# A change to a kernel

A Trainium2 kernel in Tile for eight cores. Each change is traced through the code before it is run; then its result is given, and at the end why.

## The inputs

From the reference program:

~~~python
D_MODEL = 2048
BATCH = 1
SEQ = 256
DEPTH = 2
N_A_LAYERS = DEPTH // 2
N_B_LAYERS = DEPTH - N_A_LAYERS
SSM_GROUP = 16
SSM_GROUPS = D_MODEL // SSM_GROUP
SSM_STATE = 64
SCAN_CHUNK = 128
HEAD_DIM = 128
N_HEADS = D_MODEL // HEAD_DIM
DILATION_CFG = ((128, 1), (512, 4), (2048, 16))
N_GROUPS = len(DILATION_CFG)
ATTN_BLOCK = 128
D_FF = -(-8 * D_MODEL // (3 * 256)) * 256
EPS = 1e-6
kernel_name = 'yoco_s5_dilated_window_hybrid'
_drawn_inputs = setup_float32
def setup_float32(seed: int = 0) -> dict:
    key = jax.random.key(0)
    ks = jax.random.split(key, 24)
    f32 = jnp.float32
    d = D_MODEL
    qkv_w = N_HEADS * HEAD_DIM
    nrm = lambda k, shape, scale: jax.random.normal(k, shape, f32) * scale
    n_idx = jnp.arange(SSM_STATE, dtype=f32)
    x = jax.random.normal(ks[0], (BATCH, SEQ, d), f32)
    mix_norm = 1.0 + nrm(ks[1], (DEPTH, d), 0.02)
    ffn_norm = 1.0 + nrm(ks[2], (DEPTH, d), 0.02)
    ssm_a_re = -0.5 + nrm(ks[3], (N_A_LAYERS, SSM_GROUPS, SSM_STATE), 0.01)
    ssm_a_im = math.pi * n_idx + nrm(ks[4], (N_A_LAYERS, SSM_GROUPS, SSM_STATE), 0.01)
    ssm_log_dt = jax.random.uniform(ks[5], (N_A_LAYERS, SSM_GROUPS), f32, math.log(1e-3), math.log(1e-1))
    ssm_b_re = nrm(ks[6], (N_A_LAYERS, SSM_GROUPS, SSM_STATE, SSM_GROUP), SSM_GROUP ** -0.5)
    ssm_b_im = nrm(ks[7], (N_A_LAYERS, SSM_GROUPS, SSM_STATE, SSM_GROUP), SSM_GROUP ** -0.5)
    ssm_c_re = nrm(ks[8], (N_A_LAYERS, SSM_GROUPS, SSM_GROUP, SSM_STATE), SSM_STATE ** -0.5)
    ssm_c_im = nrm(ks[9], (N_A_LAYERS, SSM_GROUPS, SSM_GROUP, SSM_STATE), SSM_STATE ** -0.5)
    ssm_d = nrm(ks[10], (N_A_LAYERS, d), 1.0)
    w_glu = nrm(ks[11], (N_A_LAYERS, d, 2 * d), d ** -0.5)
    kv_norm = 1.0 + nrm(ks[12], (d,), 0.02)
    w_kv = nrm(ks[13], (d, 2 * qkv_w), d ** -0.5)
    k_norm = 1.0 + nrm(ks[14], (HEAD_DIM,), 0.02)
    w_q = nrm(ks[15], (N_B_LAYERS, d, N_GROUPS * qkv_w), d ** -0.5)
    q_norm = 1.0 + nrm(ks[16], (N_B_LAYERS, N_GROUPS, HEAD_DIM), 0.02)
    w_o = nrm(ks[17], (N_B_LAYERS, qkv_w, d), qkv_w ** -0.5)
    w_gate_up = nrm(ks[18], (DEPTH, d, 2 * D_FF), d ** -0.5)
    w_down = nrm(ks[19], (DEPTH, D_FF, d), D_FF ** -0.5)
    return {'x': x, 'mix_norm': mix_norm, 'ffn_norm': ffn_norm,
            'ssm_a_re': ssm_a_re, 'ssm_a_im': ssm_a_im, 'ssm_log_dt': ssm_log_dt,
            'ssm_b_re': ssm_b_re, 'ssm_b_im': ssm_b_im, 'ssm_c_re': ssm_c_re, 'ssm_c_im': ssm_c_im,
            'ssm_d': ssm_d, 'w_glu': w_glu, 'kv_norm': kv_norm, 'w_kv': w_kv, 'k_norm': k_norm,
            'w_q': w_q, 'q_norm': q_norm, 'w_o': w_o, 'w_gate_up': w_gate_up, 'w_down': w_down}
def setup_float32(seed=0):
    import zlib
    import numpy as np
    out = dict(_drawn_inputs(seed))
    spreads = {}
    factors = {'mix_norm': 5.224,
     'ffn_norm': 2.847,
     'ssm_a_re': 8.0,
     'kv_norm': 6.842,
     'k_norm': 8.0,
     'q_norm': 8.0}
    for name, (base, spread) in spreads.items():
        noise = np.random.default_rng([zlib.crc32(name.encode()), seed]).standard_normal(out[name].shape)
        drawn = base * np.exp(spread * noise) if base else spread * noise
        out[name] = jnp.asarray(drawn.astype(out[name].dtype))
    for name, factor in factors.items():
        out[name] = (out[name] * factor).astype(out[name].dtype)
    return out
def setup_inputs():
    return {k: jnp.asarray(v).astype(jnp.bfloat16) for k, v in setup_float32(0).items()}
~~~

## The kernel

This version passes the check below. Parts that the changes do not touch are left out, as marked.

~~~python
import math
from contextlib import ExitStack
import ml_dtypes
import numpy as np
import concourse.bass as bass
from concourse import mybir
F32 = mybir.dt.float32
BF16 = mybir.dt.bfloat16
F16 = mybir.dt.float16
ACT = mybir.ActivationFunctionType
ALU = mybir.AluOpType
AX = mybir.AxisListType
# ... lines 13 to 20 left out
MAGIC = 12582912.0
# ... lines 22 to 48 left out
def _consts():
    p = np.arange(128)
    ident = np.eye(128)
    sel = (p[:, None] % 8 == p[None] % 8).astype(float)
    e16 = (p[:, None] // 8 == np.arange(16)[None]).astype(float)
# ... lines 54 to 56 left out
    c32 = np.repeat(np.arange(1, 33)[None], 128, 0)
    early = np.concatenate([ident, sel, e16, m16, ones, kc, c32], 1)
# ... lines 59 to 70 left out
def kernel(tc, ins, outs):
    nc = tc.nc
    V, A, P, T, S = nc.vector, nc.scalar, nc.gpsimd, nc.tensor, nc.sync
    out = outs[0]
    es = ExitStack()
    with es:
# ... lines 77 to 83 left out
        def tptile(name, dt=F32):
            return ps.tile([128, 512], dt, name=name, tag="tp", bufs=2)
        I32 = mybir.dt.int32
        def rsqrt(dst, x, n, lazy=False):
            y = work.tile([128, n], F32, name=f"rq_y{n}", bufs=4)
            a = work.tile([128, n], F32, name=f"rq_a{n}", bufs=4)
            xh = work.tile([128, n], F32, name=f"rq_x{n}", bufs=4)
            g = 0.703952253
            ops = [
                lambda: V.tensor_scalar(a[:].bitcast(I32), x.bitcast(I32), 1, None, ALU.logical_shift_right),
                lambda: V.tensor_scalar(xh[:], x, 0.5 * g ** 3, None, ALU.mult),
                lambda: V.tensor_scalar(y[:].bitcast(I32), a[:].bitcast(I32), -1, 0x5F1FFFF9, ALU.mult, ALU.add),
            ]
            for xs, c, d in ((x, -2.38924456, y[:]), (xh[:], -1.5 * g, dst)):
                if n == 1:
                    ops.append(lambda xs=xs: V.scalar_tensor_tensor(a[:], y[:], xs, y[:], ALU.mult, ALU.mult))
                else:
                    ops.append(lambda xs=xs: V.tensor_tensor(a[:], y[:], xs, ALU.mult))
                    ops.append(lambda: V.tensor_tensor(a[:], a[:], y[:], ALU.mult))
                ops.append(lambda c=c, d=d: V.scalar_tensor_tensor(d, a[:], c, y[:], ALU.add, ALU.mult))
            if lazy:
                return ops
            for f in ops:
                f()
        early_np, late_np = _consts()
        early_d = nc.inline_tensor(early_np, name="c_early")
        late_d = nc.inline_tensor(late_np, name="c_late")
        slope_d = nc.inline_tensor(_slopes(), name="c_slope")
        s5 = ExitStack()
        s5p = s5.enter_context(tc.tile_pool(name="s5p", bufs=1))
        ldt_in = s5p.tile([128, 16], BF16, name="ldt_in")
        are = s5p.tile([128, 8], BF16, name="are")
# ... lines 116 to 122 stand in the diff
        rows = misc.tile([16, 128], BF16, name="rows")
        A.preload_act_table_set("exp_and_others")
        S.dma_start(out=ldt_in[:], in_=ins["ssm_log_dt"][0:1, :].to_broadcast([128, 16]))
        S.dma_start(out=are[:], in_=ins["ssm_a_re"][0].rearrange("(a b) p -> (b p) a", b=2))
        S.dma_start(out=cst[:], in_=early_d[:, :])
        S.dma_start(out=xres_b[:], in_=ins["x"][0].rearrange("(a p) d -> p a d", p=128))
        S.dma_start(out=aim[:], in_=ins["ssm_a_im"][0].rearrange("(a b) p -> (b p) a", b=2))
        pid = S.partition_id()
        for ri, nm in enumerate(("re", "im")):
            P.dma_start(out=ct[:, ri], in_=ins["ssm_c_" + nm][0].rearrange("g h p -> h g p"))
        for g2 in range(2):
# ... lines 134 to 140 stand in the diff
        m16 = cst[:, 272:400]
        ones1 = cst[:, 400:401]
        kc = cst[:, 401:419]
        c32 = cst[:, 419:451]
        hold_on = [None]
        sticky = [True]
        recent = []
        def hold(inst):
            hold_on[0] = inst
        def sync_on(inst, dep):
            tc.add_manual_dep(inst.ins, dep.ins.name, mybir.DependencyInfo(mybir.DependencyClass.Sync, mybir.DependencyReason.DATA), reason="pace")
        def wload(dst, src, depth=0):
            inst = S.dma_start(out=dst, in_=src)
            if hold_on[0] is not None:
                sync_on(inst, hold_on[0])
                if not sticky[0]:
                    hold_on[0] = None
            if depth and len(recent) >= depth:
                sync_on(inst, recent[-depth])
            recent.append(inst)
            return inst
        GQ = 4
        def gu_tiles(l):
            return [[wpool.tile([128, GQ, 2, CHUNKS[c][1]], BF16, name=f"wgu{c}{q}", tag=f"wgu{c}{q}") for q in range(NK // GQ)] for c in range(2)]
        def load_gu_part(ws, l, c, qs, depth=0, js=(0, 1)):
            c0, cn, _ = CHUNKS[c]
            for q in qs:
                for j in js:
                    wload(ws[c][q][:, :, j],
                          ins["w_gate_up"][l, q * GQ * 128:(q + 1) * GQ * 128, bass.ds(pid * FFC + (j * FF + c0), cn)].rearrange("(k p) n -> p k n", p=128), depth)
        def load_gu(l):
            ws = gu_tiles(l)
            for c in range(2):
                load_gu_part(ws, l, c, range(4), 3)
# ... lines 175 to 177 left out
        def load_dn(ws, l, part, depth=0):
            wd = [ins["w_down"][l, r * FFC:(r + 1) * FFC, :] for r in range(8)]
            if part == 0:
                todo = []
                for r, w in enumerate(ws):
# ... lines 183 to 186 left out
            else:
                todo = [lambda r=r, w=w: wload(w[:], wd[r][320:704].rearrange("(j p) n -> p j n", p=128), depth) for r, w in enumerate(ws)]
            for f in todo:
                f()
        rows_loads = [
            lambda: S.dma_start(out=rows[0:4, :], in_=ins["mix_norm"].rearrange("l (k p) -> (l k) p", p=128)),
            lambda: S.dma_start(out=rows[4:6, :], in_=ins["kv_norm"].rearrange("(k p) -> k p", p=128)),
            lambda: S.dma_start(out=rows[6:8, :], in_=ins["ssm_d"][0].rearrange("(k p) -> k p", p=128)),
            lambda: S.dma_start(out=rows[8:12, :], in_=ins["ffn_norm"].rearrange("l (k p) -> (l k) p", p=128)),
            lambda: S.dma_start(out=rows[12:13, :], in_=ins["k_norm"].rearrange("(k p) -> k p", p=128)),
            lambda: S.dma_start(out=rows[13:16, :], in_=ins["q_norm"][0]),
        ]
        wglu = wpool.tile([128, NK, 2, 256], BF16, name="wglu", tag="wglu")
        for q in range(4):
            for j in range(2):
                wload(wglu[:, 4 * q:4 * q + 4, j],
                      ins["w_glu"][0, q * 512:(q + 1) * 512, bass.ds(pid * 256 + j * 2048, 256)].rearrange("(k p) n -> p k n", p=128))
# ... lines 204 to 206 left out
        load_gu_part(wgu1, 0, 0, range(4))
        load_gu_part(wgu1, 0, 1, (0,), js=(0,))
# ... lines 209 to 217 left out
        def send(dst, src, view=None):
            sem = cc.sems[sem_i[0]]
            sem_i[0] += 1
            n = cc.remote_dma_broadcast_einops(dst[:].bitcast(view) if view else dst[:], src.bitcast(view) if view else src, remote_sem=sem, repeat="R p f -> S p R f")
# ... lines 222 to 224 left out
        NP = 18
        ET = mybir.EngineType
        sched = tc.manual_schedule(engines={ET.DVE, ET.Activation, ET.Pool, ET.PE})
        sched.__enter__()
        hpi = s5p.tile([128, 1], F32, name="hpi")
        P.memset(hpi[:], math.pi / 2)
        St = [s5p.tile([128, 2, 8, 32], F16, name=f"St{h}") for h in range(2)]
        bm = s5p.tile([128, 2, 8, 2, 16], BF16, name="bm")
        P.memset(bm[:], 0.0)
        P.memset(St[0][:], 0.0)
        P.memset(St[1][:], 0.0)
        dt8 = s5p.tile([128, 8], F32, name="dt8")
        for b in range(2):
            A.activation(dt8[64 * b:64 * b + 64], ldt_in[64 * b:64 * b + 64].rearrange("p (a b) -> p b a", b=2)[:, b], ACT.Exp)
        for ri, nm in enumerate(("re", "im")):
            A.dma_start(out=bt[:, ri], in_=ins["ssm_b_" + nm][0].rearrange("(a b) p h -> (b p) a h", b=2))
        rate = s5p.tile([128, 2, 8], F32, name="rate")
        V.scalar_tensor_tensor(rate[:, 0], are[:], -1e-4, dt8[:], ALU.min, ALU.mult)
        V.scalar_tensor_tensor(rate[:, 1], aim[:], INV_2PI, dt8[:], ALU.mult, ALU.mult)
        lrli = s5p.tile([128, 2, 8], F32, name="lrli")
        P.tensor_scalar(lrli[:, 0], are[:], -1e-4, None, ALU.min)
        P.tensor_copy(lrli[:, 1], aim[:])
        ssq = s5p.tile([128, 2], F32, name="ssq")
        junk = s5p.tile([128, 2, 256], BF16, name="junk")
        for h in range(2):
            A.activation(junk[:, h], xres_b[:, h], ACT.Square, accum_out=ssq[:, h:h + 1])
        bk = lambda a: a.unsqueeze(2).to_broadcast([128, NP, 8])
        bg_ = lambda a: a.unsqueeze(1).to_broadcast([128, NP, 8])
        a0 = s5p.tile([128, NP, 8], F32, name="a0")
        a1 = s5p.tile([128, NP, 8], F32, name="a1")
        arg = s5p.tile([128, 2, NP, 8], F32, name="arg")
        mk = s5p.tile([128, NP, 8], F32, name="mk")
        V.tensor_tensor(mk[:], bk(kc), bg_(rate[:, 0]), ALU.mult)
        mag = s5p.tile([128, NP, 8], F32, name="mag")
# ... lines 259 to 264 stand in the diff
        send(ssT, ssq[:])
        trig = s5p.tile([128, 2, NP, 8], F32, name="trig")
        A.activation(trig[:, 0], arg[:, 0], ACT.Sin, scale=SIN_SCALE)
        A.activation(trig[:, 1], arg[:, 1], ACT.Sin, scale=-SIN_SCALE, bias=hpi[:])
        bg = s5p.tile([128, 2, 8, 16], F16, name="bg")
# ... lines 270 to 277 stand in the diff
                T.matmul(w[:, 0:451], lhsT=ident, rhs=cst[:], start=True, stop=True)
        den = s5p.tile([128, 4, 8], F32, name="den")
        P.tensor_tensor(den[:, 0], lrli[:, 0], lrli[:, 0], ALU.mult)
        P.tensor_tensor(den[:, 1], lrli[:, 1], lrli[:, 1], ALU.mult)
        P.tensor_tensor(den[:, 2], den[:, 0], den[:, 1], ALU.add)
# ... lines 283 to 291 stand in the diff
                o = (ri * 8 + gp) * 16
                T.matmul(c_ps[:, o:o + 16], lhsT=ct[:, ri, 2 * gp:2 * gp + 2, :].rearrange("h b p -> h (b p)"), rhs=ident[0:16, 0:16], start=True, stop=True)
# ... lines 294 to 318 stand in the diff
            lambda: V.tensor_reduce(r[:], ssT[:].rearrange("p r s -> p s r"), AX.X, ALU.add),
            lambda: V.tensor_scalar(r[:], r[:], 1.0 / D, EPS, ALU.mult, ALU.add),
        ] + rsqrt(rq[:], r[:], 2, lazy=True)
        def nxt(n=1):
            for _ in range(n):
                if steps:
                    steps.pop(0)()
        pgm(0)
        nxt()
        pgm(1)
        nxt()
# ... lines 330 to 357 stand in the diff
        m2 = s5p.tile([128, 2, 9, 8], F32, name="m2")
        ilb = lambda i: il[:, i].unsqueeze(1).unsqueeze(1).to_broadcast([128, 2, 9, 8])
        P.tensor_tensor(m1[:], dl[:], ilb(0), ALU.mult)
        P.tensor_tensor(m2[:], dl[:], ilb(1), ALU.mult)
# ... lines 362 to 367 stand in the diff
            for q in range(2):
                if ri == 1 and q == 1:
                    for h in range(2):
# ... lines 371 to 380 stand in the diff
        A.activation(rot[:, 0], rarg[:, 0], ACT.Sin, scale=SIN_SCALE)
        rsin, rcos = rot[:, 0], rot[:, 1]
        U = s5p.tile([128, 16, 32], F16, name="U")
        R = s5p.tile([128, 32], F32, name="R")
        V.tensor_copy(R[:], R_ps[:, 0:32])
        V.tensor_tensor(U[:], u_ps[:].rearrange("p (g c) -> p g c", c=32), R[:].unsqueeze(1).to_broadcast([128, 16, 32]), ALU.mult)
        v_ps = mmtile("v_ps")
        for ri in range(2):
            for gp in range(8):
                for g2 in range(2):
                    o = (ri * 8 + gp) * 32
                    T.matmul(v_ps[64 * g2:64 * g2 + 64, o:o + 32], lhsT=G[:, ri, gp, 64 * g2:64 * g2 + 64], rhs=U[:, 2 * gp + g2], start=True, stop=True)
        warm(5)
        vv = s5p.tile([128, 2, 8, 32], F16, name="vv")
        for h in range(2):
            A.copy(vv[:, :, :, 16 * h:16 * h + 16], v_ps[:].rearrange("p (a g c) -> p a g c", a=2, g=8)[:, :, :, 16 * h:16 * h + 16])
        A.copy(bm[0:64, :, :, 0], bg[0:64])
        A.copy(bm[64:128, :, :, 1], bg[64:128])
        for h in range(2):
            A.activation(dgr[:, h], ident, ACT.Copy, scale=rq[:, h:h + 1])
        uc_ps = [mmtile(f"uc_ps{h}") for h in range(2)]
        uc = s5p.tile([128, 2, 2, 128], F16, name="uc")
        for h in range(2):
            for t in range(2):
                T.matmul(uc_ps[h][:, t * 128:(t + 1) * 128], lhsT=xres_b[:, h, t * 128:(t + 1) * 128], rhs=dgr[:, h], start=True, stop=True)
            A.copy(uc[:, h].rearrange("p t k -> p (t k)"), uc_ps[h][:, 0:256])
        rows_ps = tptile("rows_ps")
        T.matmul(rows_ps[:, 0:16], lhsT=rows[:, :], rhs=ident[0:16, 0:16], start=True, stop=True)
        par = misc.tile([128, 18], F32, name="par")
        A.copy(par[:, 0:16], rows_ps[:, 0:16])
        A.preload_act_table_set("gelu_apprx_tanh_and_others")
        warm(3)
        sw = lambda a, h: a[:, :, 16 * h:16 * h + 16].unsqueeze(1).to_broadcast([128, 2, 8, 16])
        W = [s5p.tile([128, 2, 8, 16], F16, name=f"W{h}") for h in range(2)]
        Z = [s5p.tile([128, 2, 8, 16], F16, name=f"Z{h}") for h in range(2)]
        t1 = [s5p.tile([128, 2, 8, 16], F16, name=f"t1{h}") for h in range(2)]
        t2 = [s5p.tile([128, 2, 8, 16], F16, name=f"t2{h}") for h in range(2)]
        cz = s5p.tile([128, 2, 8], F32, name="cz")
        def rotate_in(h, between=lambda: None):
            vh = vv[:, :, :, 16 * h:16 * h + 16]
            V.tensor_tensor(t1[h][:], vh, sw(rcos, h), ALU.mult)
            V.tensor_tensor(t2[h][:], vh, sw(rsin, h), ALU.mult)
            between()
            V.tensor_tensor(W[h][:, 0], t1[h][:, 0], t2[h][:, 1], ALU.add)
            V.tensor_tensor(W[h][:, 1], t1[h][:, 1], t2[h][:, 0], ALU.subtract)
        def scan(h):
            V.tensor_tensor_scan(fl(Z[h]), fl(rho), fl(W[h]), 0.0, ALU.mult, ALU.add)
        def rotate_out(h):
            V.tensor_tensor(t1[h][:], Z[h][:], sw(rcos, h), ALU.mult)
# ... lines 430 to 446 stand in the diff
        diagd = s5p.tile([128, 2, 128], F16, name="diagd")
        for t in range(2):
            P.tensor_scalar(diagd[:, t], ident, par[:, 16 + t:17 + t], YS, ALU.mult, ALU.mult)
        ffn_g = par[:, 8:12]
        gkq = misc.tile([128, 3], F32, name="gkq")
        P.tensor_scalar(gkq[:], par[:, 13:16], par[:, 12:13], None, ALU.mult)
        P.tensor_copy(St[1][:, :, :, 0], St[0][:, :, :, 16])
# ... lines 454 to 463 stand in the diff
        def make_bd(t, eng):
            eng.tensor_tensor(
                BD[:, t], ksb[:, t].unsqueeze(2).to_broadcast([128, 8, 8, 16]),
                m16.rearrange("p (a b) -> p a b", b=16).unsqueeze(1).to_broadcast([128, 8, 8, 16]), ALU.mult)
        make_bd(0, V)
        make_bd(1, V)
        y_ps, y2 = [None, None], [None, None]
        def intra(h):
            y_ps[h] = mmtile(f"y_ps{h}")
            yv = y_ps[h][:, 0:256].rearrange("p (t c s) -> p t c s", t=2, s=8)
            for t in range(2):
                T.matmul(y_ps[h][:, t * 128:(t + 1) * 128], lhsT=diagd[:, t], rhs=uc[:, h, t], start=(t == 0), stop=False, skip_group_check=True)
            for t in range(2):
                uv = uc[:, h, t].rearrange("p (c s) -> p c s", s=8)
                for k in range(8):
                    T.matmul(yv[:, t, :, k:8], lhsT=BD[:, t, k].rearrange("p a b -> p (a b)"), rhs=uv[:, :, 0:8 - k], start=False, stop=False, skip_group_check=True)
        def carry_out(h, evac):
            y2_ps = [tptile(f"y2_ps{h}{g2}") for g2 in range(2)]
# ... lines 482 to 492 stand in the diff
                dst = y2[h][:, :, :, g2].rearrange("p t a h -> p a h t")
                evac[g2](dst, src)
        gpay = [work.tile([128, 2, 128], F16, name=f"gpay{h}", tag=f"gpay{h}", bufs=1) for h in range(2)]
        def finish(h):
            yv = y_ps[h][:, 0:256].rearrange("p (t c s) -> p t c s", t=2, s=8)
            for t in range(2):
                for jh in range(2):
                    jj = 2 * t + jh
                    for s in range(8):
                        T.matmul(
                            yv[64 * jh:64 * jh + 64, t, :, s],
                            lhsT=y2[h][:, s].rearrange("p a b h -> p (a b h)"),
                            rhs=ident[:, 32 * jj:32 * jj + 16], start=False, stop=(s == 7 and jh == 1 and t == 1), skip_group_check=True)
            act = A.activation(gpay[h][:].rearrange("p t k -> p (t k)"), y_ps[h][:, 0:256], ACT.Gelu_apprx_tanh, scale=1.0 / YS)
            send(gT[h], gpay[h][:].rearrange("p t k -> p (t k)"))
            hold(act)
            if h == 0:
                load_gu_part(wgu1, 0, 1, (0,), js=(1,))
            load_gu_part(wgu1, 0, 1, (1 + h,))
        carry_out(0, (A.copy, A.copy))
        intra(0)
        finish(0)
        intra(1)
        warm(2)
        rotate_in(1)
        V.tensor_tensor(W[1][:, :, :, 0], W[1][:, :, :, 0], cz[:], ALU.add)
        scan(1)
        rotate_out(1)
        carry_out(1, (V.tensor_copy, A.copy))
        warm(2)
        finish(1)
        send(nrmT, par[:, 2:6])
# ... lines 525 to 537 left out
        late = es.enter_context(tc.tile_pool(name="late", bufs=1, reuse_waits="tile"))
# ... lines 539 to 542 left out
        def emit(mms, inserts=None):
            inserts = inserts or {}
            first = None
            for i, m in enumerate(mms):
                if i in inserts:
                    inserts[i]()
                inst = m()
                first = first or inst
            return first
# ... lines 552 to 558 left out
        def exit_b(st, dst, gcols, between=lambda: None):
            xb, pay, rest = st
            tps = [tptile("xtp"), mmtile("xtp1")]
            for k in range(2):
                T.matmul(tps[k][:, 0:128], lhsT=xb[:, k * 128:(k + 1) * 128], rhs=ident, start=True, stop=True)
            if gcols is None:
                A.copy(pay[:, 0:128], tps[0][:, 0:128])
# ... lines 566 to 573 left out
        def row_mean(src):
            t = work.tile([128, 1], F32, name="rs_t", bufs=4)
            V.tensor_reduce(t[:], src[:, :, 256:258].bitcast(F32), AX.XY, ALU.add)
            V.tensor_scalar(t[:], t[:], 1.0 / D, EPS, ALU.mult, ALU.add)
# ... lines 578 to 584 left out
        def glu_mm(h):
            pt_ = [mmtile("glu_a"), mmtile("glu_g")]
            return pt_, [
                lambda k=k, j=j: T.matmul(pt_[j][:, 0:256], lhsT=tok(gT[h], k), rhs=wglu[:, k, j], start=(k == 0), stop=(k == NK - 1))
# ... lines 589 to 593 left out
        def glu_post(h, pt_, th):
            V.scalar_tensor_tensor(th[:], th[:], 1.0, pt_[0][:, 0:256], ALU.add, ALU.mult)
            return exit_a(lambda o: V.scalar_tensor_tensor(o, th[:], 0.5, xres_b[:, h], ALU.mult, ALU.add), X1[:, h])
        def gu_mm(xT, ws, ci):
# ... lines 598 to 600 left out
            for k in range(NK):
                for j, p in enumerate((pg, pu)):
                    ms.append(lambda k=k, j=j, p=p: T.matmul(
                        p[:, 0:cn], lhsT=tok(xT, k), rhs=ws[ci][k // GQ][:, k % GQ, j], start=(k == 0), stop=(k == NK - 1)))
            return (pg, pu), ms
        def gu_post_a(ps_, rr, ci):
# ... lines 607 to 612 left out
            if ci == 0:
                A.copy(hb[:, 320:384], hb[:, 256:320])
            return hb
        def gu_post_t(hb, ci):
# ... lines 617 to 619 left out
            for j, (o, n) in enumerate(tiles):
                T.matmul(tp[0:n, j * 128:(j + 1) * 128], lhsT=hb[:, o - c0:o - c0 + n], rhs=ident, start=True, stop=True)
# ... lines 622 to 628 left out
        def dn_mm(wdn, hd, c0=0, cn=256):
# ... lines 630 to 632 left out
            for i, (ci, r_, j) in enumerate(order):
                ms.append(lambda i=i, ci=ci, r_=r_, j=j: T.matmul(
                    acc[:, 0:cn], lhsT=hd[ci][:, r_, j * 128:(j + 1) * 128], rhs=wdn[ci][r_][:, j, c0:c0 + cn], start=(i == 0), stop=(i == len(order) - 1)))
            return acc, ms
        pA, ms = glu_mm(0)
        th = {}
        emit(ms, {16: lambda: th.update(a=glu_gate(pA))})
        sA = glu_post(0, pA, th["a"])
        pB, ms = glu_mm(1)
        emit(ms, {9: lambda: hold(exit_b(sA, x1T[0], ffn_g[:, 0:2])), 16: lambda: th.update(b=glu_gate(pB))})
        load_gu_part(wgu1, 0, 1, (3,))
# ... lines 644 to 648 left out
        pa, ms = gu_mm(x1T[0], wgu1, 0)
        emit(ms, {9: lambda: exit_b(sB, x1T[1], ffn_g[:, 0:2])})
        wkv = wpool.tile([128, NK, 2, 256], BF16, name="wkv", tag="wglu")
        for q in range(4):
            for j in range(2):
                wload(wkv[:, 4 * q:4 * q + 4, j],
                      ins["w_kv"][q * 512:(q + 1) * 512, bass.ds(pid * 256 + j * 2048, 256)].rearrange("(k p) n -> p k n", p=128), 4)
        lc = comm.tile([128, 4, 256], BF16, name="lc", tag="x1T0")
        S.dma_start(out=lc[:], in_=late_d[:, :].rearrange("p (a b) -> p a b", a=4))
        sl6 = late.tile([128, 6], F32, name="sl6")
        S.dma_start(out=sl6[:], in_=slope_d[bass.ds(pid, 1), :].to_broadcast([128, 6]))
        wq = late.tile([128, NK, 3, 256], BF16, name="wq")
        def load_wq(qs, depth=0):
            for q in qs:
                for j in range(3):
                    wload(wq[:, 4 * q:4 * q + 4, j],
                          ins["w_q"][0, q * 512:(q + 1) * 512, bass.ds(pid * 256 + j * 2048, 256)].rearrange("(k p) n -> p k n", p=128), depth)
# ... lines 666 to 678 left out
        pa, ms = gu_mm(x1T[0], wgu1, 1)
        emit(ms, {12: lambda: gu_post_b(h0, 0, hT[0][0])})
        h1 = gu_post_a(pa, rA, 1)
        rB = row_scale(x1T[1])
        pa, ms = gu_mm(x1T[1], wgu1, 0)
        emit(ms, {12: lambda: gu_post_b(h1, 1, hT[0][1])})
        h2 = gu_post_a(pa, rB, 0)
        pa, ms = gu_mm(x1T[1], wgu1, 1)
        def mid():
            gu_post_b(h2, 0, hT[1][0])
            scale_kv(range(0, 8))
        emit(ms, {12: mid})
        h3 = gu_post_a(pa, rB, 1)
        pair_up(hT[0])
        acc, ms = dn_mm(wdn1, hT[0])
        def mid():
            gu_post_b(h3, 1, hT[1][1])
            scale_kv(range(8, 16))
        emit(ms, {16: mid})
        sA = exit_a(lambda o: V.tensor_tensor(o, acc[:, 0:256], X1[:, 0], ALU.add), X2[:, 0])
        pair_up(hT[1])
        acc_b, ms = dn_mm(wdn1, hT[1])
        nsl6 = late.tile([128, 6], F32, name="nsl6")
        bias = hcomm.tile([128, 6, 256], F32, name="bias", tag="hT00")
        def make_bias():
            V.tensor_scalar(nsl6[:], sl6[:], -1.0, None, ALU.mult)
            for i in range(6):
                V.scalar_tensor_tensor(bias[:, i], lc[:, 0], nsl6[:, i:i + 1], lc[:, 1 + i % 3], ALU.mult, ALU.add)
        def mid():
            hold(exit_b(sA, x2T[0], None))
            make_bias()
        emit(ms, {10: mid})
        wo = late.tile([128, NK, 256], BF16, name="wo")
        for q in range(4):
            wload(wo[:, 4 * q:4 * q + 4], ins["w_o"][0, q * 512:(q + 1) * 512, :].rearrange("(k p) n -> p k n", p=128), 3)
        wgu2 = gu_tiles(1)
        load_gu_part(wgu2, 1, 0, (0, 1), 3)
        sB = exit_a(lambda o: V.tensor_tensor(o, acc_b[:, 0:256], X1[:, 1], ALU.add), X2[:, 1])
# ... lines 717 to 719 left out
        P.memset(epsc[:], EPS)
        qlog = late.tile([128, 1], F32, name="qlog")
        P.memset(qlog[:], math.log(256 * 128.0 ** -0.5))
        def scales(h, t):
# ... lines 724 to 726 left out
            V.tensor_scalar(sc[:, 2:3], sc[:, 0:1], -0.5, qlog[:], ALU.mult, ALU.add)
# ... lines 728 to 734 left out
        def kv_mm(h):
            pk = mmtile("pk")
            return pk, [
                lambda k=k: T.matmul(pk[:], lhsT=tok(x2T[h], k), rhs=wkv[:, k].rearrange("p a b -> p (a b)").bitcast(F16), start=(k == 0), stop=(k == NK - 1))
# ... lines 739 to 752 left out
        def kv_post_b(h, kb):
            for hd in range(2):
                tp = tptile(f"ktp{hd}")
                T.matmul(tp[:, 0:128], lhsT=kb[:, hd * 128:(hd + 1) * 128], rhs=ident, start=True, stop=True)
# ... lines 757 to 762 left out
        def q_mm(h, hd):
            pq = mmtile("pq")
            ms = []
            for k0 in (0, 8, 12):
                for g in range(3):
                    for k in range(k0, (8, 12, 16)[(k0 > 0) + (k0 > 8)]):
                        ms.append(lambda g=g, k=k: T.matmul(
# ... lines 770 to 778 left out
        def norms_mm(h, hd, q_, sq, sc):
            sq_ps = tptile("sq_ps")
            for g in range(3):
                T.matmul(sq_ps[:, g:g + 1], lhsT=sq[:, g * 128:(g + 1) * 128], rhs=ones1, start=True, stop=True)
            qs = work.tile([128, 3], F32, name="qs")
            inv_sqrt(qs[:], sq_ps[:, 0:3], sc, sc[:, 2:3])
            att[h, hd] = qs
        def scores_mm(h, hd, q_, sq, sc):
            nk = 128 * (h + 1)
            sps = [mmtile("sp") for _ in range(1 + h)]
            for g in range(3):
                o = (g % 2) * nk if h else g * nk
                T.matmul(sps[g // 2 if h else 0][:, o:o + nk], lhsT=q_[:, g], rhs=kT[:, hd, g, 0:nk], start=True, stop=True)
            att[h, hd] = sps, att[h, hd]
        def biased(h, hd, gs=range(3)):
# ... lines 794 to 796 left out
            for g in gs:
                o = (g % 2) * nk if h else g * nk
                V.scalar_tensor_tensor(s_[:, g], sps[g // 2 if h else 0][:, o:o + nk], qs[:, g:g + 1], bias[:, hd * 3 + g, 256 - nk:256], ALU.mult, ALU.add)
        def softmax(h, hd, between=lambda: None):
# ... lines 801 to 811 left out
            V.tensor_scalar(dz[:], ident, z[:], None, ALU.mult)
            att[h, hd] = (e, dz)
        def probs_mm(h, hd):
            nk = 128 * (h + 1)
            e, dz = att[h, hd]
            ep = tptile("ep")
            for kb_ in range(h + 1):
                for g in range(3):
                    T.matmul(ep[:, kb_ * 128:(kb_ + 1) * 128], lhsT=e[:, g, kb_ * 128:(kb_ + 1) * 128], rhs=dz[:], start=(g == 0), stop=(g == 2))
            et = late.tile([128, 256], BF16, name="et", bufs=2)
            A.copy(et[:, 0:nk], ep[:, 0:nk])
            att[h, hd] = et
        def values_mm(h, hd, ap_):
            et = att[h, hd]
            op = tptile("op")
            for kb_ in range(h + 1):
                T.matmul(op[:, 0:128], lhsT=vt[:, kb_, hd * 128:(hd + 1) * 128], rhs=et[:, kb_ * 128:(kb_ + 1) * 128], start=(kb_ == 0), stop=(kb_ == h))
            last = V.tensor_copy(ap_[:, hd], op[:, 0:128])
            if hd == 1:
                send(aT[h], ap_[:].rearrange("p a b -> p (a b)"))
            return last
        def wo_mm(h):
            acc = mmtile("oacc")
            return acc, [
                lambda k=k: T.matmul(acc[:, 0:256], lhsT=tok(aT[h], k), rhs=wo[:, k], start=(k == 0), stop=(k == NK - 1)) for k in range(NK)]
        pkA, ms = kv_mm(0)
        scale_x(0, range(0, 4))
        scA = {}
        def mid():
            hold(exit_b(sB, x2T[1], None))
            A.preload_act_table_set("natural_log_exp_and_others")
            scA["t"] = scales(0, row_mean(x2T[0]))
# ... lines 844 to 850 stand in the diff
        aT = [comm.tile([128, 8, 256], F16, name=f"aT{h}", tag=f"gT{h}") for h in range(2)]
        x3T = [comm.tile([128, 8, 258], F16, name=f"x3T{h}", tag=f"x1T{h}") for h in range(2)]
        ctx = ExitStack()
        cc = ctx.enter_context(tc.collective(replica_groups=GROUPS, sems=4, shared_outs=[t[:] for t in aT + x3T]))
        sem_i[0] = 0
        X3 = misc.tile([128, 2, 256], F32, name="X3", tag="X1")
        tB = {}
        kbA = kv_post_a(0, pkA, scA, lambda: tB.update(t=row_mean(x2T[1])))
        scB = scales(1, tB["t"])
        ap_ = [late.tile([128, 2, 128], F16, name="apay", bufs=2) for h in range(2)]
        pq, ms = q_mm(0, 0)
        emit(ms, {36: lambda: kv_post_b(0, kbA)})
        qA0 = q_post_a(pq)
        scale_x(1, range(0, 2))
        pq, ms = q_mm(0, 1)
        def mid():
            v_post(0, pkA, scA)
            scores_mm(0, 0, *qA0, scA)
            biased(0, 0)
            softmax(0, 0, lambda: scale_x(1, range(2, 5)))
        emit(ms, {11: lambda: norms_mm(0, 0, *qA0, scA), 19: mid})
        qA1 = q_post_a(pq)
        pkB, ms = kv_mm(1)
        def mid():
            scores_mm(0, 1, *qA1, scA)
# ... lines 876 to 886 stand in the diff
        qB0 = q_post_a(pq)
        oA, ms = wo_mm(0)
        def mid():
            v_post(1, pkB, scB)
            scores_mm(1, 0, *qB0, scB)
            biased(1, 0, range(2))
        emit(ms, {5: lambda: norms_mm(1, 0, *qB0, scB), 9: mid})
        s3A = exit_a(lambda o: V.tensor_tensor(o, oA[:, 0:256], X2[:, 0], ALU.add), X3[:, 0])
        biased(1, 0, range(2, 3))
        pq, ms = q_mm(1, 1)
        emit(ms, {10: lambda: hold(exit_b(s3A, x3T[0], ffn_g[:, 2:4], lambda: softmax(1, 0)))})
        load_gu_part(wgu2, 1, 1, range(1, 4), 3)
        wdn2 = [dn_tiles(wpool, 0), dn_tiles(late, 1)]
        for part in range(2):
            load_dn(wdn2[part], 1, part, 3)
        qB1 = q_post_a(pq)
        probs_mm(1, 0)
        pa, ms = gu_mm(x3T[0], wgu2, 0)
        def mid():
            scores_mm(1, 1, *qB1, scB)
            biased(1, 1)
            softmax(1, 1)
            st["rA"] = row_scale(x3T[0])
            A.preload_act_table_set("silu_and_others")
        st = {}
        emit(ms, {3: lambda: norms_mm(1, 1, *qB1, scB), 6: lambda: values_mm(1, 0, ap_[1]), 7: mid, 30: lambda: probs_mm(1, 1)})
        pa0 = pa
        pa, ms = gu_mm(x3T[0], wgu2, 1)
        oB, mo = wo_mm(1)
        def out_b():
            emit(mo)
            st["s3"] = exit_a(lambda o: V.tensor_tensor(o, oB[:, 0:256], X2[:, 1], ALU.add), X3[:, 1])
        def mid():
            values_mm(1, 1, ap_[1])
            st["h0"] = gu_post_a(pa0, st["rA"], 0)
        emit(ms, {2: mid, 14: out_b, 19: lambda: exit_b(st["s3"], x3T[1], ffn_g[:, 2:4])})
# ... lines 923 to 936 left out
        pa, ms = gu_mm(x3T[1], wgu2, 0)
        emit(ms, {12: lambda: gu_post_b(h1, 1, hT2[0][1])})
        h2 = gu_post_a(pa, rB, 0)
        pa, ms = gu_mm(x3T[1], wgu2, 1)
        emit(ms, {12: lambda: gu_post_b(h2, 0, hT2[1][0])})
        h3 = gu_post_a(pa, rB, 1)
        pair_up(hT2[0])
        accA, ms = dn_mm(wdn2, hT2[0])
        emit(ms, {16: lambda: gu_post_b(h3, 1, hT2[1][1])})
        def finish_out(h, acc, dst, c0, cn):
            xo = work.tile([128, 256], BF16, name="xo")
            V.tensor_tensor(xo[:, 0:cn], acc[:, 0:cn], X3[:, h, c0:c0 + cn], ALU.add)
            send(dst, xo[:, 0:cn])
            S.dma_start(
# ... lines 951 to 953 left out
        for i in range(2):
            accB, ms = dn_mm(wdn2, hT2[1], 128 * i, 128)
            emit(ms)
# ... lines 957 to 959 left out
~~~

## The check

Each version is built for the chip and then run in the instruction-level simulator with its race detector on. The run must end, and the outputs must be finite and agree with the reference within bounds. A version can fail by a data race, a semaphore race, a deadlock, NaN or inf, wrong values, a read of memory that it has not written, or a refusal by the build. The simulator fills memory that was never written with NaN and refuses most reads of bytes that still belong to an earlier tile. Tile gives a tile its slot at its first write; tiles of one tag take their slots in the order in which the code first writes them, while other ready work may be reordered; a deadlock over slots is found when the kernel is built.

## Change 1, to the kernel above

~~~diff
--- before.py
+++ after.py
@@ -116,7 +116,7 @@
         aim = s5p.tile([128, 8], BF16, name="aim")
         cst = misc.tile([128, early_np.shape[1]], BF16, name="cst")
         xres_b = misc.tile([128, 2, 256], BF16, name="xres_b")
-        x32 = s5p.tile([32, 8, 256], BF16, name="x32")
+        x128 = s5p.tile([128, 8, 64], BF16, name="x128")
         gmB = s5p.tile([128, 8, 16], BF16, name="gmB")
         bt = s5p.tile([128, 2, 8, 16], BF16, name="bt")
         ct = s5p.tile([16, 2, 16, 64], BF16, name="ct")
@@ -134,7 +134,9 @@
             S.dma_start(
                 out=gmB[64 * g2:64 * g2 + 64],
                 in_=ins["mix_norm"][0:1, :].rearrange("o (a b h) -> o a b h", b=2, h=16)[:, :, g2].to_broadcast([64, 8, 16]))
-        S.dma_start(out=x32[:], in_=ins["x"][0].rearrange("(c s) d -> c s d", s=8))
+        for i in range(4):
+            (S, P)[i % 2].dma_start(
+                out=x128[32 * i:32 * i + 32], in_=ins["x"][0][:, 64 * i:64 * i + 64].rearrange("(c s) d -> c s d", s=8))
         ident = cst[:, 0:128]
         sel = cst[:, 128:256]
         e16 = cst[:, 256:272]
@@ -259,6 +261,8 @@
         A.activation(mag[:], mk[:], ACT.Exp)
         A.preload_act_table_set("silu_and_others")
         V.tensor_tensor(a0[:], bk(kc), bg_(rate[:, 1]), ALU.mult)
+        nident = s5p.tile([128, 128], BF16, name="nident")
+        V.tensor_scalar(nident[:], ident, -1.0, None, ALU.mult)
         V.tensor_scalar(a1[:], a0[:], MAGIC, MAGIC, ALU.add, ALU.subtract)
         V.tensor_tensor(arg[:, 0], a0[:], a1[:], ALU.subtract)
         V.scalar_tensor_tensor(arg[:, 1], arg[:, 0], -1.0, arg[:, 0], ALU.mult, ALU.max)
@@ -270,8 +274,8 @@
         for ri in range(2):
             P.tensor_tensor(bg[:, ri], bt[:, ri], gmB[:], ALU.mult)
         bx = [s5p.tile([128, 8, 16, 8], F16, name=f"bx{i}") for i in range(2)]
-        for ri in range(2):
-            V.tensor_copy(bx[ri][:], bg[:, ri].unsqueeze(3).to_broadcast([128, 8, 16, 8]))
+        V.tensor_copy(bx[0][:], bg[:, 0].unsqueeze(3).to_broadcast([128, 8, 16, 8]))
+        A.copy(bx[1][:], bg[:, 1].unsqueeze(3).to_broadcast([128, 8, 16, 8]))
         def warm(n):
             w = mmtile("warm")
             for _ in range(n):
@@ -283,9 +287,8 @@
         V.reciprocal(den[:, 3], den[:, 2])
         il = s5p.tile([128, 2, 8], F32, name="il")
         P.tensor_tensor(il[:], lrli[:], den[:, 3].unsqueeze(1).to_broadcast([128, 2, 8]), ALU.mult)
-        xg = s5p.tile([32, 16, 16, 8], F16, name="xg")
-        for g0 in (0, 8):
-            A.copy(xg[:, g0:g0 + 8].rearrange("p g h s -> p g s h"), x32[:, :, g0 * 16:g0 * 16 + 128].rearrange("p s (g h) -> p g s h", h=16))
+        xg = s5p.tile([128, 4, 16, 8], F16, name="xg")
+        A.copy(xg[:].rearrange("p g h s -> p s g h"), x128[:].rearrange("p s (g h) -> p s g h", h=16))
         c_ps = mmtile("c_ps")
         for ri in range(2):
             for gp in range(8):
@@ -294,25 +297,23 @@
         warm(3)
         u_ps = mmtile("u_ps")
         for g in range(16):
-            T.matmul(u_ps[:, g * 32:(g + 1) * 32], lhsT=xg[:, g].rearrange("p h s -> p (h s)"), rhs=ident[0:32, 0:32], start=True, stop=True)
+            T.matmul(u_ps[:, g * 32:(g + 1) * 32], lhsT=xg[32 * (g // 4):32 * (g // 4) + 32, g % 4].rearrange("p h s -> p (h s)"), rhs=cst[32 * (g // 4):32 * (g // 4) + 32, 32 * (g // 4):32 * (g // 4) + 32], start=True, stop=True)
         cx = [s5p.tile([128, 8, 16, 9], F16, name=f"cx{i}") for i in range(2)]
         def spread_c(ri):
             A.activation(cx[ri][:], c_ps[:, ri * 128:(ri + 1) * 128].rearrange("p (g h) -> p g h", h=16).unsqueeze(3).to_broadcast([128, 8, 16, 9]), ACT.Copy, scale=(YS, -YS)[ri])
         spread_c(0)
-        rho = s5p.tile([128, 2, 8, 16], F32, name="rho")
-        P.tensor_copy(rho[:], mag[:, 8, :].unsqueeze(1).unsqueeze(3).to_broadcast([128, 2, 8, 16]))
-        P.memset(rho[:, :, :, 0], 0.0)
+        spread_c(1)
         ra = s5p.tile([128, 8, 32], F32, name="ra")
         rb = s5p.tile([128, 8, 32], F32, name="rb")
         rarg = s5p.tile([128, 2, 8, 32], F32, name="rarg")
-        P.tensor_tensor(ra[:], arg[:, 0, 8, :].unsqueeze(2).to_broadcast([128, 8, 32]), c32.unsqueeze(1).to_broadcast([128, 8, 32]), ALU.mult)
-        P.tensor_scalar(rb[:], ra[:], MAGIC, MAGIC, ALU.add, ALU.subtract)
-        P.tensor_tensor(rarg[:, 0], ra[:], rb[:], ALU.subtract)
+        def rot_args():
+            V.tensor_tensor(ra[:], arg[:, 0, 8, :].unsqueeze(2).to_broadcast([128, 8, 32]), c32.unsqueeze(1).to_broadcast([128, 8, 32]), ALU.mult)
+            V.tensor_scalar(rb[:], ra[:], MAGIC, MAGIC, ALU.add, ALU.subtract)
+            V.tensor_tensor(rarg[:, 0], ra[:], rb[:], ALU.subtract)
         pg = s5p.tile([128, 2, 8, 8], F16, name="pg")
         pgm = lambda ri: V.tensor_tensor(pg[:, ri].rearrange("p g s -> p s g"), trig[:, ri, 10:18], mag[:, 10:18], ALU.mult)
         r = s5p.tile([128, 2], F32, name="r")
         rq = s5p.tile([128, 2], F32, name="rq")
-        GT = s5p.tile([128, 2, 8, 16, 8], F16, name="GT")
         gt = [s5p.tile([128, 8, 16, 8], F16, name=f"gt{i}") for i in range(4)]
         pv = lambda i: pg[:, i].unsqueeze(2).to_broadcast([128, 8, 16, 8])
         steps = [
@@ -330,28 +331,15 @@
         pw = s5p.tile([128, 2, 10, 8], F32, name="pw")
         V.tensor_tensor(pw[:], trig[:, :, 0:10], mag[:, 0:10].unsqueeze(1).to_broadcast([128, 2, 10, 8]), ALU.mult)
         nxt(2)
-        V.tensor_tensor(gt[1][:], pv(0), bx[1][:], ALU.mult)
-        nxt()
-        V.tensor_tensor(gt[0][:], pv(1), bx[0][:], ALU.mult)
-        nxt()
-        for q in range(2):
-            c_ = slice(4 * q, 4 * q + 4)
-            V.tensor_tensor(GT[:, 0, c_], gt[0][:, c_], gt[1][:, c_], ALU.subtract)
+        for i, (p_, b_) in ((0, (1, 0)), (3, (0, 0)), (1, (0, 1)), (2, (1, 1))):
+            V.tensor_tensor(gt[i][:], pv(p_), bx[b_][:], ALU.mult)
             nxt()
-        V.tensor_tensor(gt[2][:], pv(1), bx[1][:], ALU.mult)
-        nxt()
-        V.tensor_tensor(gt[3][:], pv(0), bx[0][:], ALU.mult)
-        nxt()
-        for q in range(2):
-            c_ = slice(4 * q, 4 * q + 4)
-            V.tensor_tensor(GT[:, 1, c_], gt[2][:, c_], gt[3][:, c_], ALU.add)
-            nxt()
-            if q == 0:
-                nxt(9)
-                re16 = s5p.tile([128, 2, 16], F16, name="re16")
-                dgr = s5p.tile([128, 2, 128], F16, name="dgr")
-                for h in range(2):
-                    V.tensor_scalar(re16[:, h], e16, rq[:, h:h + 1], None, ALU.mult)
+        nxt(9)
+        re16 = s5p.tile([128, 2, 16], F16, name="re16")
+        dgr = s5p.tile([128, 2, 128], F16, name="dgr")
+        for h in range(2):
+            V.tensor_scalar(re16[:, h], e16, rq[:, h:h + 1], None, ALU.mult)
+        rot_args()
         dl = s5p.tile([128, 2, 9, 8], F32, name="dl")
         P.tensor_tensor(dl[:], pw[:, :, 1:10], pw[:, :, 0:9], ALU.subtract)
         m1 = s5p.tile([128, 2, 9, 8], F32, name="m1")
@@ -362,6 +350,11 @@
         pc = s5p.tile([128, 2, 8, 9], F16, name="pc")
         P.tensor_tensor(pc[:, 1].rearrange("p g k -> p k g"), m1[:, 0], m2[:, 1], ALU.subtract)
         P.tensor_tensor(pc[:, 0].rearrange("p g k -> p k g"), m1[:, 1], m2[:, 0], ALU.add)
+        npc = s5p.tile([128, 8, 9], F16, name="npc")
+        P.tensor_tensor(npc[:].rearrange("p g k -> p k g"), m2[:, 1], m1[:, 0], ALU.subtract)
+        rho = s5p.tile([128, 2, 8, 16], F32, name="rho")
+        P.tensor_copy(rho[:], mag[:, 8, :].unsqueeze(1).unsqueeze(3).to_broadcast([128, 2, 8, 16]))
+        P.memset(rho[:, :, :, 0], 0.0)
         G = s5p.tile([128, 2, 8, 128], F16, name="G")
         R_ps = tptile("R_ps")
         for ri in range(2):
@@ -371,10 +364,9 @@
                         T.matmul(R_ps[:, h * 16:(h + 1) * 16], lhsT=sel, rhs=re16[:, h], start=True, stop=True)
                 g_ps = mmtile(f"g_ps{ri}{q}")
                 for i in range(4):
-                    T.matmul(g_ps[:, i * 128:(i + 1) * 128], lhsT=GT[:, ri, 4 * q + i].rearrange("p h s -> p (h s)"), rhs=ident, start=True, stop=True)
+                    for n, (m_, id_) in enumerate((((0, ident), (1, nident[:])), ((3, ident), (2, ident)))[ri]):
+                        T.matmul(g_ps[:, i * 128:(i + 1) * 128], lhsT=gt[m_][:, 4 * q + i].rearrange("p h s -> p (h s)"), rhs=id_, start=(n == 0), stop=(n == 1))
                 A.copy(G[:, ri, 4 * q:4 * q + 4].rearrange("p b c -> p (b c)"), g_ps[:])
-            if ri == 0:
-                spread_c(1)
         rot = s5p.tile([128, 2, 8, 32], F16, name="rot")
         A.activation(rarg[:, 1], rarg[:, 0], ACT.Abs)
         A.activation(rot[:, 1], rarg[:, 1], ACT.Sin, scale=-SIN_SCALE, bias=hpi[:])
@@ -430,17 +422,17 @@
             V.tensor_tensor(t2[h][:], Z[h][:], sw(rsin, h), ALU.mult)
             V.tensor_tensor(St[h][:, 0, :, 1:17], t1[h][:, 0], t2[h][:, 1], ALU.subtract)
             V.tensor_tensor(St[h][:, 1, :, 1:17], t1[h][:, 1], t2[h][:, 0], ALU.add)
-        OC = s5p.tile([128, 2, 8, 16, 9], F16, name="OC")
+        OC = s5p.tile([128, 8, 16, 9], F16, name="OC")
         ot = [s5p.tile([128, 8, 16, 9], F16, name=f"ot{i}") for i in range(4)]
         qv = lambda i: pc[:, i].unsqueeze(2).to_broadcast([128, 8, 16, 9])
-        P.tensor_tensor(ot[3][:], qv(1), cx[0][:], ALU.mult)
+        P.tensor_tensor(ot[3][:], npc[:].unsqueeze(2).to_broadcast([128, 8, 16, 9]), cx[0][:], ALU.mult)
+        P.tensor_tensor(ot[2][:], qv(0), cx[1][:], ALU.mult)
         V.tensor_tensor(ot[0][:], qv(0), cx[0][:], ALU.mult)
         V.tensor_tensor(ot[1][:], qv(1), cx[1][:], ALU.mult)
-        V.tensor_tensor(ot[2][:], qv(0), cx[1][:], ALU.mult)
-        P.tensor_tensor(OC[:, 0], ot[0][:], ot[1][:], ALU.add)
         rotate_in(0)
         scan(0)
-        V.tensor_tensor(OC[:, 1], ot[2][:], ot[3][:], ALU.subtract)
+        V.tensor_tensor(OC[:], ot[0][:], ot[1][:], ALU.add)
+        terms = ((0, OC), (1, ot[2]), (1, ot[3]))
         rotate_out(0)
         P.tensor_tensor(cz[:], Z[0][:, :, :, 15], mag[:, 8, :].unsqueeze(1).to_broadcast([128, 2, 8]), ALU.mult)
         P.tensor_tensor(par[:, 16:18], par[:, 0:2], par[:, 6:8], ALU.mult)
@@ -454,10 +446,10 @@
         k_ps = tptile("k_ps")
         for gp in range(8):
             po = 32 * (gp % 4)
-            for ri in range(2):
+            for n, (ri, o_) in enumerate(terms):
                 T.matmul(
                     k_ps[po:po + 32, (gp // 4) * 128:(gp // 4) * 128 + 128],
-                    lhsT=bm[:, ri, gp].rearrange("p a b -> p (a b)"), rhs=OC[:, ri, gp, :, 0:8], start=(ri == 0), stop=(ri == 1))
+                    lhsT=bm[:, ri, gp].rearrange("p a b -> p (a b)"), rhs=o_[:, gp, :, 0:8], start=(n == 0), stop=(n == 2))
         ksb = s5p.tile([128, 2, 8, 16], F16, name="ksb")
         A.copy(ksb[:].rearrange("p t k h -> p t h k"), k_ps[:, 0:256].rearrange("p (t h k) -> p t h k", t=2, h=16))
         BD = s5p.tile([128, 2, 8, 8, 16], F16, name="BD")
@@ -482,11 +474,11 @@
             for gp in range(8):
                 jj, aa = gp // 2, gp % 2
                 for g2 in range(2):
-                    for ri in range(2):
+                    for n, (ri, o_) in enumerate(terms):
                         T.matmul(
                             y2_ps[g2][32 * jj:32 * jj + 32, aa * 128:(aa + 1) * 128],
-                            lhsT=St[h][64 * g2:64 * g2 + 64, ri, gp, :], rhs=OC[64 * g2:64 * g2 + 64, ri, gp, :, 1:9],
-                            start=(ri == 0), stop=(ri == 1))
+                            lhsT=St[h][64 * g2:64 * g2 + 64, ri, gp, :], rhs=o_[64 * g2:64 * g2 + 64, gp, :, 1:9],
+                            start=(n == 0), stop=(n == 2))
             y2[h] = s5p.tile([128, 8, 2, 2, 16], F16, name=f"y2{h}")
             for g2 in range(2):
                 src = y2_ps[g2][:, 0:256].rearrange("p (a h t) -> p a h t", a=2, h=16)
@@ -844,7 +836,6 @@
         emit(ms, {4: mid})
         scA = scA["t"]
         load_gu_part(wgu2, 1, 0, (2, 3), 3)
-        load_gu_part(wgu2, 1, 1, (0,), 3)
         scale_x(0, range(4, 16))
         ctx.close()
         scb = hcomm.tile([128, 2, 768], F32, name="scb", tag="hT11")
@@ -876,11 +867,12 @@
             biased(0, 1)
             softmax(0, 1, lambda: scale_x(1, range(5, 8)))
             scale_x(1, range(8, 12))
-        emit(ms, {3: lambda: (probs_mm(0, 0), norms_mm(0, 1, *qA1, scA)), 5: mid, 8: lambda: values_mm(0, 0, ap_[0]), 15: lambda: probs_mm(0, 1)})
+        emit(ms, {4: lambda: (probs_mm(0, 0), norms_mm(0, 1, *qA1, scA)), 5: mid, 8: lambda: values_mm(0, 0, ap_[0]), 15: lambda: probs_mm(0, 1)})
         pq, ms = q_mm(1, 0)
         kbB = {}
         def tail_a():
-            values_mm(0, 1, ap_[0])
+            hold(values_mm(0, 1, ap_[0]))
+            load_gu_part(wgu2, 1, 1, (0,), 3)
             scale_x(1, range(12, 16))
             kbB["t"] = kv_post_a(1, pkB, scB)
         emit(ms, {6: tail_a, 32: lambda: kv_post_b(1, kbB["t"])})
~~~

### Trace

1. Hunks in order.
 - `x32` [32,8,256] becomes `x128` [128,8,64].
 - One load becomes four, on S and P alternately.
 - `nident` is new, written on DVE.
 - `bx[1]` moves from DVE to ACT.
 - `xg` becomes [128,4,16,8], filled by one ACT copy.
 - The `u_ps` matmuls read partitions `32*(g//4)` of `xg` and `cst`.
 - `spread_c(1)` moves up; `rho` moves down; the `ra`/`rb`/`rarg` chain goes from Pool to DVE inside `rot_args`.
 - `GT` goes; each `g_ps` block is accumulated from two `gt` matmuls.
 - `npc` is new; `OC` loses its `ri` dimension.
 - `k_ps` and `y2_ps` sum three `terms`.
 - The load of `wgu2` chunk 1, q=0 moves behind `hold(values_mm(0, 1, ap_[0]))`; an emit index goes from 3 to 4.

2. Loads of `x128`. Is every byte written, and with which columns? For i=0 partitions 0..31 take columns 0..63; i=1 takes 32..63 and 64..127; i=3 takes 96..127 and 192..255. Source `"(c s) d -> c s d"` with s=8 is [32,8,64], equal to the destination slice. The inner run is 64 contiguous bf16 elements, and the destination steps partitions in dim 0 only. All 128 partitions are filled, before the only reader.

3. `xg`. The output view is "p s g h" over [128,4,16,8], giving [128,8,4,16]; the input `x128` as "p s (g h)" with h=16 gives [128,8,4,16]. Group g=5 has columns 80..95, which lie in block 1 (64..127) at local group 1; the matmul reads `xg[32:64, 1]`. Since 5//4=1 and 5%4=1, the index is right. For g=15 it is partitions 96..127, local 3, columns 240..255. The values agree with the old layout.

4. `u_ps` operands. For g=4, lhsT is `xg[32:64, 0]`, K=32 and M=128; rhs is `cst[32:64, 32:64]`. The early constants begin with `ident`, so that block is a 32x32 identity, and both operands start at partition 32. The arithmetic closes.

5. `u_ps` destination. Which row tiles write which bank? `u_ps = mmtile("u_ps")` is one tile, and its columns `g * 32` run to 512 fp32, exactly one 2 KiB bank. g=0..3 use row tile 0, g=4..7 row tile 32, g=8..11 row tile 64, g=12..15 row tile 96. Every output is `u_ps[:, ...]`, so all four quadrants are touched each time. Around the first change, g=3 writes columns 96..127 from rows 0..31 and g=4 writes columns 128..159 from rows 32..63, back to back in the PE queue.

6. Does anything separate those two writes? The loop body is the matmul alone: no wait, no other bank in between. The Trainium skill on PSUM says that different row tiles may not access one bank at the same time, that software must see to it, and that such writes raise `PSUM_COLLISION`, disjoint columns being no help at four or more fp32 columns. Here each matmul has 32. The TensorE page has matmuls in distinct row groups run concurrently, starting about 4 ns apart. In-order start and completion is therefore not separation.

7. Could Tile insert the wait? Its bank tracker leaves two TensorE instructions with queue order only, and that is not enough across row tiles; a separate PSUM tile per row tile is what makes it safe. The old loop read `xg[:, g]` on 32 partitions and `ident[0:32, 0:32]`, so all sixteen matmuls sat on row tile 0 and could not conflict. By contrast `carry_out` gives `y2_ps[0]` and `y2_ps[1]` a tile each for row halves 0 and 64. The suspicion stands: an unordered PSUM bank conflict at g=3/4, repeated at 7/8 and 11/12.

8. `gt` products. Old `GT[0]` was gt0 − gt1 and `GT[1]` was gt2 + gt3. The new loop writes gt0=pg1·bx0, gt3=pg0·bx0, gt1=pg0·bx1, gt2=pg1·bx1, the same products. For ri=0 the PE adds gt0·ident and gt1·nident; `nident` is `ident` times −1.0, exact in bf16 and written earlier on DVE. Each 128-column group finishes before the next one's `start`, so the bank-wide bit clear harms no open sum; K=128 throughout means one row tile.

9. `steps`. Two entries plus nine from `rsqrt` with n=2 make 11. Pops are 1+1+2+4, then `nxt(9)`, 17 in all, so `rq` is complete before `re16` is written. `rot_args()` runs on DVE before the ACT `Abs` reads `rarg[:, 0]`; its inputs `arg` and `c32` are older. No cycle shows: ACT needs `g_ps`, PE needs `gt` and `re16`, and DVE precedes both.

10. `spread_c(1)` reads `c_ps` right after `spread_c(0)`; the data were written by the `c_ps` matmuls above. `bx[1]` on ACT reads `bg[:, 1]` from Pool, both SBUF. `rho` is still written before `scan(0)`.

11. `OC` signs. Old `OC[:, 1]` was ot2 − pc1·cx0. With `npc` = m2[1] − m1[0] = −pc1, new ot3 is −pc1·cx0, so ot2 + ot3 gives the same sum. `k_ps` runs n=0,1,2 with start at 0 and stop at 2; gp=0 and gp=4 share quadrant 0 but follow one another complete. In `carry_out`, each `y2_ps[g2]` sees only row half g2, as before. `OC` is written on DVE before its PE readers; all of its 8x16x9 elements are covered.

12. `wgu2` chunk 1, q=0. Its earlier tenant's last reader is `gu_mm(x1T[1], wgu1, 1)`, well before. The load waits on a DVE copy that needs no part of `wgu2`, and the reader `gu_mm(x3T[0], wgu2, 1)` is later. The tag `wgu10` is still loaded before q=1..3. Space falls: `GT` (4096 bytes), half of `OC`, and three quarters of `xg` and `x32` go, against 256 for `nident` and 144 for `npc`.

13. Weighing. Layout, signs, counts and load order hold. What remains is the row-tile conflict in `u_ps`, reached early and independent of the scheduling of other engines, because adjacent PE matmuls with nothing between them form it. The forecast is a PSUM bank conflict reported by the race detector at the g=3 to g=4 step.

Verdict before the run: it fails with a data race (chance of passing: 9 in 100).

### Result

The version failed with a data race.

~~~text
concourse.bass_interp.WorkerRaceCondition: Worker process crashed during simulation: 1 (exit code 1), 2 (exit code 1), 3 (exit code 1), 4 (exit code 1), 6 (exit code 1)
Worker 1 raised bass_rust.PsumBankConflict: PSUM bank conflict (core 0): PE WRITE(u_ps_270) and the earlier PE WRITE(u_ps_270) both use PSUM bank 4, partitions 0-31, and nothing orders them: the earlier instruction is PE instruction #46 and engine PE is only synchronized with PE instructions through #0. PSUM collision: two Tensor Engine matmuls from different row tiles (stationary operands at SBUF partitions 0 and 32, tiling mode 32x128) write the same PSUM bank quadrant (partitions 0-127 and 0-127) without ordering. The PE array runs different row tiles of one tiling mode concurrently; on trn [cut]
Prior Instruction I-274 :  PE Matmult out=[dt.float32@u_ps_270_set+96:[[512, 128], [1, 32]]] in=[dt.bfloat16@cst_115_set:[[451, 32], [1, 32]], dt.float16@xg_247_set+384:[[512, 32], [1, 128]]] start_tensor_calc=True stop_tensor_calc=True tile_size=(32, 128) tile_position=(0, 0) ldweights=False  layer=timed_kernel
Current Instruction I-275 :  PE Matmult out=[dt.float32@u_ps_270_set+128:[[512, 128], [1, 32]]] in=[dt.bfloat16@cst_115_set+14464:[[451, 32], [1, 32]], dt.float16@xg_247_set+16384:[[512, 32], [1, 128]]] start_tensor_calc=True stop_tensor_calc=True tile_size=(32, 128) tile_position=(32, 0) ldweights=False  layer=timed_kernel
Prior Instruction Traceback:
File "kernel.py", line 300, in kernel
T.matmul(u_ps[:, g * 32:(g + 1) * 32], lhsT=xg[32 * (g // 4):32 * (g // 4) + 32, g % 4].rearrange("p h s -> p (h s)"), rhs=cst[32 * (g // 4):32 * (g // 4) + 32, 32 * (g // 4):32 * (g // 4) + 32], start=True, stop=True)
~~~

## Trying a fix

Steps 5 to 7 found it: PE I-274 is g=3 (`u_ps` +96, `tile_position=(0, 0)`), I-275 g=4 (+128, `(32, 0)`), both in bank 4. Contracting all 128 partitions against ident's 32-column block puts every matmul on one row tile, without taking another PSUM bank.

~~~diff
--- before.py
+++ after.py
@@ -298,5 +298,5 @@
         u_ps = mmtile("u_ps")
         for g in range(16):
-            T.matmul(u_ps[:, g * 32:(g + 1) * 32], lhsT=xg[32 * (g // 4):32 * (g // 4) + 32, g % 4].rearrange("p h s -> p (h s)"), rhs=cst[32 * (g // 4):32 * (g // 4) + 32, 32 * (g // 4):32 * (g // 4) + 32], start=True, stop=True)
+            T.matmul(u_ps[:, g * 32:(g + 1) * 32], lhsT=xg[:, g % 4].rearrange("p h s -> p (h s)"), rhs=cst[:, 32 * (g // 4):32 * (g // 4) + 32], start=True, stop=True)
         cx = [s5p.tile([128, 8, 16, 9], F16, name=f"cx{i}") for i in range(2)]
         def spread_c(ri):
~~~

The 32 identity columns are zero outside partitions 32*(g//4) onward, so the other three blocks of finite, fully written `xg` add exact zeros and the result is unchanged. All sixteen matmuls have K=128 and one row tile, and queue order suffices. Shapes close at 128x128 and 128x32; no tile or byte is added. What remains is a fault hidden behind this early stop, in the three-term sums or the moved weight load; both traced clean. Chance of passing: 88 in 100.

The patched version passed the check.

The run confirms that one row tile for all sixteen `u_ps` matmuls removes the conflict and that the outputs stay within bounds; the patched version was not run on a chip. The patch cures the fault. It gives up the 32-row operands, and with them any overlap of row tiles: three quarters of each contraction now adds zeros. The identity columns of block `g // 4` are nonzero only on partitions `32 * (g // 4)` to `32 * (g // 4) + 31`, which is the range that "onward" stands for above. The run tested the remaining hunks only together.

## Why change 1 failed

The deciding rule is stated by the Trainium skill's PSUM page and by the message: matmuls from different row tiles of one tiling mode may not write one bank quadrant without ordering, disjoint columns included. In the kernel before the change `xg[:, g]` had 32 partitions, so every `u_ps` matmul used row tile 0 and queue order was enough.

A chip would be harmed: the PSUM page measured error 1004 for such writes at four or more columns, and here there are 32 (this kernel: not run).

The trace in hindsight. The forecast was right. Step 5 decided it with its map of row tiles onto one bank; steps 6 and 7 hold in denying that queue order or Tile separates the writes. The boundaries 7/8 and 11/12 follow by the same arithmetic but are not named by the message. Recounted: 2+9 lazy steps against 17 pops; `GT` 4096 bytes, `xg` 4096 to 1024, `x32` at 4096 to `x128` at 1024, `nident` 256, `npc` 144; all agree with the trace. The patched version keeps the rest of the change, which settles the doubts of steps 8 to 12 for the simulator only. Step 12's tenancy of `wgu10` leans on printed readers, with some lines left out.

To carry over. When a change puts matmuls on different row tiles, by operands that start at different partition offsets such as 0, 32, 64 and 96, list the PSUM bank and quadrants each row tile writes. Row tiles of one tiling mode that share a quadrant of one bank need ordering or separate PSUM tiles, whatever columns they use. Where the operand fills all 128 partitions with finite values, contracting over all of them against a block of identity columns leaves one row tile.
